# A change to a kernel

A Trainium2 kernel in Tile. Each change is traced through the code before it is run; then its result is given, and at the end why.

## The inputs

From the reference program:

~~~python
D_MODEL = 1024
BATCH = 1
SEQ = 512
DEPTH = 2
GRID_W = 64
CTX_LEN = 256
HEAD_DIM = 64
D_FF = 4 * D_MODEL
NORM_EPS = 1e-6
ROPE_BASE = 10000.0
NEG_INF = -1e30
GROUP_W = D_MODEL // 4
D_MIX = 4 * GROUP_W
NA_HEADS = GROUP_W // HEAD_DIM
WIN_H = 8
WIN_W = 16
NA_QBLK_W = 16
NA_KSPAN_W = 32
SWA_HEADS = GROUP_W // HEAD_DIM
SWA_KV_HEADS = 2
SWA_WINDOW = 128
SWA_BLOCK = 128
MLA_HEADS = 4
MLA_Q_LORA = 256
MLA_KV_LORA = 128
MLA_NOPE = 64
MLA_ROPE = 32
MLA_V = GROUP_W // MLA_HEADS
MLA_BLOCK = 128
SSD_INNER = GROUP_W
SSD_HEAD_DIM = 64
SSD_HEADS = SSD_INNER // SSD_HEAD_DIM
SSD_GROUPS = 2
SSD_STATE = 128
SSD_CONV = 5
SSD_CHUNK = 128
SSD_CONV_CH = SSD_INNER + 2 * SSD_GROUPS * SSD_STATE
NA_IN = 3 * NA_HEADS * HEAD_DIM
SWA_IN = (SWA_HEADS + 2 * SWA_KV_HEADS) * HEAD_DIM
MLA_IN = MLA_Q_LORA + MLA_KV_LORA + MLA_ROPE
SSD_IN = SSD_INNER + SSD_CONV_CH + 2 * SSD_HEADS
N_IN = NA_IN + SWA_IN + MLA_IN + SSD_IN
kernel_name = "hybrid_parallel_groups_dit_block"
~~~

The reference program's inputs, by name, type and shape:

~~~text
x: float32 [1, 512, 1024]
c: float32 [1, 1024]
ctx: float32 [1, 256, 1024]
c_ctx: float32 [1024]
w_mod: float32 [2, 1024, 6144]
b_mod: float32 [2, 6144]
g_norm1: float32 [2, 1024]
w_in: float32 [2, 1024, 2728]
na_rpb: float32 [2, 4, 15, 31]
swa_sink: float32 [2, 4]
mla_g_q: float32 [2, 256]
mla_g_kv: float32 [2, 128]
mla_w_uq: float32 [2, 256, 384]
mla_w_ukv: float32 [2, 128, 512]
ssd_conv_w: float32 [2, 5, 768]
ssd_conv_b: float32 [2, 768]
ssd_dt_bias: float32 [2, 2, 4]
ssd_a_log: float32 [2, 2, 4]
ssd_d: float32 [2, 4]
ssd_g_norm: float32 [2, 256]
w_out: float32 [2, 1024, 1024]
g_norm2: float32 [2, 1024]
w_mlp1: float32 [2, 1024, 4096]
w_mlp2: float32 [2, 4096, 1024]
g_final: float32 [1024]
~~~

## The kernel

This version passes the check below. Parts that the changes do not touch are left out, as marked.

~~~python
from contextlib import ExitStack
import concourse.bass as bass
import concourse.tile as tile
from concourse import mybir
from concourse._compat import with_exitstack
F32 = mybir.dt.float32
F32R = mybir.dt.float32r
I32 = mybir.dt.int32
AF = mybir.ActivationFunctionType
ALU = mybir.AluOpType
AX = mybir.AxisListType
P = 128
KD = 8
SEQ = 512
CTX = 256
T = SEQ + CTX
DEPTH = 2
EPS = 1e-6
BIG = 1e30
GW = 64
GH = 8
IN_BLOCKS = (
    [("xbc", i, 1952 + 128 * i) for i in range(6)]
    + [("z", i, 1696 + 128 * i) for i in range(2)]
    + [("cq", i, 1280 + 128 * i) for i in range(2)]
    + [("ckv", 0, 1536)]
    + [("sq", i, 768 + 128 * i) for i in range(2)]
    + [("sk", 0, 1024)]
    + [("nq", i, 128 * i) for i in range(2)]
    + [("nk", i, 256 + 128 * i) for i in range(2)]
)
BLK = {(g, i): n for n, (g, i, _) in enumerate(IN_BLOCKS)}
NB = 424
VEC = {}
_at = 0
for _n, _w in (("b_mod", 48), ("g1", 8), ("g2", 8), ("gf", 8), ("g_q", 2), ("g_kv", 1), ("conv_b", 6),
               ("conv_w", 30), ("ssd_g", 2), ("d_skip", 2), ("sink", 4), ("a_log", 8), ("dt_bias", 8)):
    VEC[_n] = (_at, _at + _w)
    _at += _w
NVEC = _at
NU = 39
OS, OM, ON, OD = 0, 2, 4, 6
REUSE = 3
WARM = (0,)
FM = 4
FB = 1
NAHEAD = (2, 4)
PACE = (6, 4, 4)
CON = {}
_at = 0
for _n, _w in (("ident", 128), ("up", 128), ("lo", 128), ("perm_s", 128), ("perm_m", 128), ("band", 384),
               ("krc", 128), ("krs", 128), ("sel", 2)):
    CON[_n] = (_at, _at + _w)
    _at += _w
NCON = _at
@with_exitstack
def kernel_body(ctx: ExitStack, tc: tile.TileContext, D: dict, out: bass.AP, dbg=None):
    nc = tc.nc
    V = nc.vector
    A = nc.scalar
    G = nc.gpsimd
    PE = nc.tensor
    counter = [0]
    def nm(s):
        counter[0] += 1
        return f"{s}_{counter[0]}"
    cp = ctx.enter_context(tc.tile_pool(name="cp", bufs=1))
    wp = ctx.enter_context(tc.tile_pool(name="wp", bufs=3))
    up = ctx.enter_context(tc.tile_pool(name="up", bufs=NU))
    kp = ctx.enter_context(tc.tile_pool(name="kp", bufs=1))
    sp = ctx.enter_context(tc.tile_pool(name="sp", bufs=2))
    ps_s = ctx.enter_context(tc.tile_pool(name="ps_s", bufs=2, space=bass.MemoryType.PSUM))
    ps_t = ctx.enter_context(tc.tile_pool(name="ps_t", bufs=4, space=bass.MemoryType.PSUM))
    def unit(tag, name, dtype=F32):
        if tag == "u":
            return up.tile([P, T], dtype, tag="u", name=name)
        return kp.tile([P, 776], dtype, tag=tag, name=name, bufs={"pr": 4, "pT": 3, "q": 3}[tag])
    def pss():
        return ps_s.tile([P, 1024], F32, tag="s", name=nm("pS"))
    def pst():
        return ps_t.tile([P, 512], F32, tag="t", name=nm("pt"))
    con = cp.tile([P, NCON], F32, tag="con", name="con")
    G.dma_start(con, D["con"])
    cv = {k: con[:, a:b] for k, (a, b) in CON.items()}
    ident = cv["ident"]
    ones = cp.tile([P, P], F32, tag="ones", name="ones")
    V.memset(ones, 1.0)
    zeros = cp.tile([P, 256], F32, tag="zeros", name="zeros")
    V.memset(zeros, 0.0)
    vecs = []
    for l in range(DEPTH):
        t = cp.tile([P, NVEC], F32, tag=f"vec{l}", name=f"vec{l}")
        G.dma_start(t, D["vec"][l])
        vecs.append({k: t[:, a:b] for k, (a, b) in VEC.items()})
        vecs[l]["conv"] = t[:, VEC["conv_b"][0]:VEC["conv_w"][1]]
    craw = cp.tile([P, KD, 2], F32, tag="craw", name="craw")
    nc.sync.dma_start(craw, D["cT"])
    cact = cp.tile([P, KD, 32], F32, tag="cact", name="cact")
    V.memset(cact, 0.0)
    cth = cp.tile([P, KD, 2], F32, tag="cth", name="cth")
    A.activation(cth, craw, AF.Tanh, scale=0.5)
    V.tensor_scalar(craw, craw, 0.5, None, ALU.mult)
    V.scalar_tensor_tensor(cact[:, :, 0:2], cth, 1.0, craw, ALU.add, ALU.mult)
    mods = [cp.tile([P, 48, 2], F32, tag=f"mod{l}", name=f"mod{l}") for l in range(DEPTH)]
    gsc = [cp.tile([P, 2, KD, 2], F32, tag=f"gsc{l}", name=f"gsc{l}") for l in range(DEPTH)]
    def mod_steps(l):
        steps = []
        for grp in range(1 if l == 0 else 0, 3):
            box = {}
            for k in range(KD):
                def step(grp=grp, k=k, box=box):
                    if k == 0:
                        box["ps"] = pst()
                    ws = []
                    for hf in range(2):
                        w = wp.tile([P, 1024], F32, tag="wr", name=nm("wm"))
                        c0 = grp * 2048 + hf * 1024
                        nc.sync.dma_start(w, D["w_mod"][l, k * P:(k + 1) * P, c0:c0 + 1024])
                        ws.append(w)
                    for g in range(4):
                        PE.matmul(box["ps"][32 * g:32 * g + 32, :], cact[:, k, :],
                                  ws[g // 2][:, (g % 2) * 512:(g % 2) * 512 + 512],
                                  start=k == 0, stop=k == KD - 1)
                    if k == KD - 1:
                        m = unit("q", nm("msb"))
                        A.copy(m[:, 0:512], box["ps"])
                        pt = pst()
                        for t in range(4):
                            PE.transpose(pt[:, t * P:(t + 1) * P], m[:, t * P:(t + 1) * P], ident)
                        dst = mods[l][:, grp * 16:(grp + 1) * 16, :].rearrange("p (g t) r -> p t g r", t=4)
                        src = pt.rearrange("p (t g c) -> p t g c", t=4, c=32)[:, :, :, 0:2]
                        V.tensor_copy(dst, src)
                        mv = mods[l][:, grp * 16:(grp + 1) * 16, :]
                        b = vecs[l]["b_mod"][:, grp * 16:(grp + 1) * 16]
                        V.tensor_tensor(mv, mv, b[:, :, None].to_broadcast([P, 16, 2]), ALU.add)
                        if grp == 0:
                            V.tensor_scalar(gsc[l][:, 0], mods[l][:, 8:16, :], 1.0, None, ALU.add)
                            V.tensor_tensor(gsc[l][:, 0], gsc[l][:, 0],
                                            vecs[l]["g1"][:, :, None].to_broadcast([P, KD, 2]), ALU.mult)
                        if grp == 2:
                            V.tensor_scalar(gsc[l][:, 1], mods[l][:, 32:40, :], 1.0, None, ALU.add)
                            V.tensor_tensor(gsc[l][:, 1], gsc[l][:, 1],
                                            vecs[l]["g2"][:, :, None].to_broadcast([P, KD, 2]), ALU.mult)
                steps.append(step)
        return steps
    def split_w(raw, shape, pool, th, tl, bufs=None):
        kw = {"bufs": bufs} if bufs else {}
        wh = pool.tile(shape, F32R, tag=th, name=nm(th), **kw)
        wl = pool.tile(shape, F32R, tag=tl, name=nm(tl), **kw)
        A.copy(wh, raw)
        V.tensor_tensor(wl, raw, wh.bitcast(F32), ALU.subtract)
        return wh, wl
    def load_w(src, nk):
        raw = wp.tile([P, nk, P], F32, tag="wr", name=nm("wr"))
        nc.sync.dma_start(raw, src)
        return split_w(raw, [P, nk, P], wp, "wh", "wl")
    def segs_of(full):
        return [(0, 0, SEQ), (1, SEQ, CTX)] if full else [(0, 0, SEQ)]
    def dense(src, acts, segs, evac, ks=range(KD), w=None):
        k0, nk = min(ks), max(ks) - min(ks) + 1
        wh, wl = w or load_w(src[:, k0:k0 + nk, :], nk)
        for s, c0, n in segs:
            ps = pst()
            mm = [(wh, 0, k) for k in ks] + [(wl, 0, k) for k in ks] + [(wh, 1, k) for k in ks]
            for i, (w, a, k) in enumerate(mm):
                PE.matmul(ps[:, :n], w[:, k - k0, :], acts[k][a][:, c0:c0 + n],
                          start=i == 0, stop=i == len(mm) - 1)
            evac(s, c0, n, ps[:, :n])
        return wh, wl
    def merge(*gens):
        gens = [[g, 0, n] for g, n in gens]
        while gens:
            g = min(gens, key=lambda x: (x[1] + 0.5) / x[2])
            try:
                next(g[0])
                g[1] += 1
            except StopIteration:
                gens.remove(g)
    def rsqrt_small(y, ss, n, tag):
        u = sp.tile([P, n], F32, tag=tag + "u", name=nm("rsu"))
        V.tensor_scalar(y.bitcast(I32), ss.bitcast(I32), -0.5, 1597463007.0, ALU.mult, ALU.add)
        for _ in range(3):
            V.tensor_tensor(u, y, y, ALU.mult)
            V.scalar_tensor_tensor(u, u, -0.5, ss, ALU.mult, ALU.mult)
            V.scalar_tensor_tensor(y, u, 1.5, y, ALU.add, ALU.mult)
    def rstd_col(sq, width, n_feat):
        nt = width // P
        pst_ = pst()
        for t in range(nt):
            PE.matmul(pst_[:, t:t + 1], sq[:, t * P:(t + 1) * P], ones[:, 0:1], start=True, stop=True)
        ss = sp.tile([P, nt], F32, tag=f"ss{nt}", name=nm("ss"))
        V.tensor_scalar(ss, pst_[:, :nt], 1.0 / n_feat, EPS, ALU.mult, ALU.add)
        rs = sp.tile([P, nt], F32, tag=f"rs{nt}", name=nm("rs"))
        rsqrt_small(rs, ss, nt, f"r{nt}")
        return rs
    def bcast(rs, width):
        nt = width // P
        pb = pss() if width > 512 else pst()
        for t in range(nt):
            PE.matmul(pb[:, t * P:(t + 1) * P], rs[:, t:t + 1].to_broadcast([P, P]), ident, start=True, stop=True)
        return pb
    def rstd_bcast(sq, width, n_feat):
        return bcast(rstd_col(sq, width, n_feat), width)
    def norm_seg(h, c0, n, order, acts, gs=None, shift=None, r=0, final=None):
        cs = slice(c0, c0 + n)
        acc = None
        for d in order:
            q = unit("q", nm("sq"))
            A.activation(q[:, :n], h[d][:, cs], AF.Square)
            if acc is None:
                acc = q
            else:
                G.tensor_tensor(acc[:, :n], acc[:, :n], q[:, :n], ALU.add)
            yield
        rs = rstd_col(acc, n, 1024)
        yield
        pb = bcast(rs, n)
        yield
        if final is not None:
            for d in order:
                final(d, cs, pb[:, :n])
                yield
            return
        if not acts:
            acts.extend((unit("u", nm("ah"), F32R), unit("u", nm("al"), F32R)) for _ in range(KD))
        for d in range(KD):
            t = unit("pr", nm("xn"))
            V.scalar_tensor_tensor(t[:, :n], h[d][:, cs], gs[:, d, r:r + 1], pb[:, :n], ALU.mult, ALU.mult)
            A.activation(acts[d][0][:, cs], t[:, :n], AF.Identity, bias=shift[:, d, r:r + 1])
            V.scalar_tensor_tensor(acts[d][1][:, cs], t[:, :n], shift[:, d, r:r + 1],
                                   acts[d][0][:, cs].bitcast(F32), ALU.add, ALU.subtract)
            yield
    def split_o(o, W):
        ah = unit("u", nm("oh"), F32R)
        al = unit("u", nm("ol"), F32R)
        A.copy(ah[:, :W], o[:, :W])
        V.tensor_tensor(al[:, :W], o[:, :W], ah[:, :W].bitcast(F32), ALU.subtract)
        return ah, al
    def dump(name, a):
        if dbg is not None and name in dbg:
            nc.sync.dma_start(dbg[name], a)
    turn = [0.0, 0.7]
    def evac(dst, src):
        turn[0] += turn[1]
        if turn[0] >= 1.0:
            turn[0] -= 1.0
            A.copy(dst, src)
        else:
            V.tensor_copy(dst, src)
    anchors = []
    LAG = 3
    def behind(fn, lag=LAG):
        if len(anchors) >= lag:
            with tc.issue_after(anchors[-lag]):
                fn()
        else:
            fn()
    def attend(q, k, parts, sinks, vt, put, sgn=-1.0):
        tabs = any(t is not None for _, _, t in parts)
        nkt = sum(n for _, n, _ in parts) // P
        probs = []
        m2 = sp.tile([P, 2], F32, tag="m2", name=nm("m2"), bufs=4)
        s2 = sp.tile([P, 2], F32, tag="s2", name=nm("s2"), bufs=4)
        at, off = [], 0
        for k0, n, tab in parts:
            at.append((0 if off == 0 else 512, off, n, tab))
            off += n
        pss2 = [pss(), pss()]
        mms = [(base + c, k0 + c, min(512, n - c)) for (base, _, n, _), (k0, _, _) in zip(at, parts)
               for c in range(0, n, 512)]
        for to, k0, w in mms:
            for a in range(2):
                PE.matmul(pss2[a][:, to:to + w], q[a], k[a][:, k0:k0 + w], start=True, stop=True)
        for a in range(2):
            ps, pr = pss2[a], unit("pr", nm("pr"))
            mcol = m2[:, a:a + 1]
            if tabs:
                first = BIG if sinks is None else sinks[a]
                for i, (base, o0, n, tab) in enumerate(reversed(at)):
                    V.tensor_tensor_reduce(pr[:, o0:o0 + n], ps[:, base:base + n],
                                           zeros[:, :n] if tab is None else tab[a], -sgn,
                                           first if i == 0 else m2x, ALU.add, ALU.min,
                                           mcol if i == len(at) - 1 else (m2x := sp.tile([P, 1], F32, tag="m2x", name=nm("mx"), bufs=4)))
                src = pr[:, :off]
            else:
                if sgn < 0:
                    V.tensor_reduce(mcol, ps[:, :off], AX.X, ALU.min)
                else:
                    V.tensor_reduce(mcol, ps[:, :off], AX.X, ALU.max, negate=True)
                if sinks is not None:
                    V.tensor_tensor(mcol, mcol, sinks[a], ALU.min)
                src = ps[:, :off]
            A.activation(pr[:, :off], src, AF.Exp, scale=-1.0 if tabs else sgn, bias=mcol, accum_out=s2[:, a:a + 1])
            if sinks is not None:
                e1 = sp.tile([P, 1], F32, tag="e1", name=nm("e1"), bufs=4)
                A.activation(e1, sinks[a], AF.Exp, scale=-1.0, bias=mcol)
                V.tensor_tensor(s2[:, a:a + 1], s2[:, a:a + 1], e1, ALU.add)
            V.reciprocal(s2[:, a:a + 1], s2[:, a:a + 1])
            A.activation(pr[:, :off], pr[:, :off], AF.Copy, scale=s2[:, a:a + 1])
            probs.append(pr)
        pts = []
        for a in range(2):
            pT = unit("pT", nm("pT"))
            for g0 in range(0, nkt, 4):
                n = min(4, nkt - g0)
                pt = pst()
                for i in range(n):
                    PE.transpose(pt[:, i * P:(i + 1) * P], probs[a][:, (g0 + i) * P:(g0 + i + 1) * P], ident)
                evac(pT[:, g0 * P:(g0 + n) * P], pt[:, :n * P])
            pts.append(pT)
        pv = pst()
        for t in range(nkt):
            for a in range(2):
                last_mm = PE.matmul(pv[64 * a:64 * a + 64, :P], vt(a, t), pts[a][:, t * P:(t + 1) * P],
                                    start=t == 0, stop=t == nkt - 1)
        anchors.append(last_mm.ins)
        put(pv[:, :P])
    dp = ctx.enter_context(tc.tile_pool(name="dp", bufs=1, space=bass.MemoryType.DRAM))
    h = []
    HQ = (nc.sync, nc.scalar)
    for d in range(KD):
        t = unit("u", nm("h"))
        HQ[d % len(HQ)].dma_start(t, D["hT"][d * P:(d + 1) * P, :])
        h.append(t)
    todo = mod_steps(0)
    def more(n=1):
        for _ in range(n):
            if todo:
                todo.pop(0)()
    hold_src = [D["hT"][d * P:(d + 1) * P, :] for d in range(KD)]
    acts = []
    def warm(n):
        ps = pst()
        for _ in range(n):
            PE.matmul(ps[:, 0:256], ones, zeros, start=True, stop=True)
    def first_mod(d):
        ps = pst()
        for k in range(KD):
            if k % 3 == 0:
                w = unit("u", nm("wm"))
                nk = min(3, KD - k)
                nc.sync.dma_start(w[:, :nk * 256], D["w_mod0"][d, :, k:k + nk, :].rearrange("p k c -> p (k c)"))
            g = k % 4
            PE.matmul(ps[32 * g:32 * g + 32, 0:256], cact[:, k, :], w[:, (k % 3) * 256:(k % 3) * 256 + 256],
                      start=k < 4, stop=k >= 4)
        m = sp.tile([P, 256], F32, tag="msb", name=nm("msb"), bufs=1)
        A.copy(m, ps[:, 0:256])
        pt = pst()
        for i in range(2):
            PE.matmul(pt[:, 2 * i:2 * i + 2], m[:, i * P:(i + 1) * P], cv["sel"], start=True, stop=True)
        mv = mods[0][:, 0:16, :].rearrange("p (i d) r -> p i d r", i=2)[:, :, d, :]
        b = vecs[0]["b_mod"][:, 0:16].rearrange("p (i d) -> p i d", i=2)[:, :, d]
        V.tensor_tensor(mv, pt[:, 0:4].rearrange("p (i r) -> p i r", i=2), b[:, :, None].to_broadcast([P, 2, 2]),
                        ALU.add)
        V.tensor_scalar(gsc[0][:, 0, d, :], mods[0][:, 8 + d, :], 1.0, vecs[0]["g1"][:, d:d + 1], ALU.add, ALU.mult)
    def first_norm():
        pbs = unit("u", nm("pbs"))
        acc = None
        warm(WARM[0])
        for d in range(KD):
            q = unit("q", nm("sq"))
            A.activation(q[:, :T], h[d], AF.Square)
            if acc is None:
                acc = q
            else:
                V.tensor_tensor(acc[:, :T], acc[:, :T], q[:, :T], ALU.add)
        rs = rstd_col(acc, T, 1024)
        first_mod(0)
        pb = bcast(rs, T)
        for d in range(1, FM):
            first_mod(d)
        A.copy(pbs[:, 0:SEQ], pb[:, 0:SEQ])
        V.tensor_copy(pbs[:, SEQ:T], pb[:, SEQ:T])
        acts.extend((unit("u", nm("ah"), F32R), unit("u", nm("al"), F32R)) for _ in range(KD))
        yield
        gs, shift = gsc[0][:, 0], mods[0][:, 0:8, :]
        for d in range(KD):
            if FB and d + FM < KD:
                first_mod(d + FM)
            for s, c0, n in segs_of(True):
                cs = slice(c0, c0 + n)
                t = unit("pr", nm("xn"))
                V.scalar_tensor_tensor(t[:, :n], h[d][:, cs], gs[:, d, s:s + 1], pbs[:, cs], ALU.mult, ALU.mult)
                A.activation(acts[d][0][:, cs], t[:, :n], AF.Identity, bias=shift[:, d, s:s + 1])
                V.scalar_tensor_tensor(acts[d][1][:, cs], t[:, :n], shift[:, d, s:s + 1],
                                       acts[d][0][:, cs].bitcast(F32), ALU.add, ALU.subtract)
            if not FB and d + FM < KD:
                first_mod(d + FM)
            yield
    rest = first_norm()
    order = ExitStack()
    order.enter_context(tc.manual_schedule(engines={nc.sync.engine}))
    next(rest)
    def transition(block, norm, parts):
        w, before = {}, iter(())
        for pi, part in enumerate(parts):
            order = range(KD) if pi % 2 == 0 else range(KD - 1, -1, -1)
            now = norm(*part, order)
            for i, d in enumerate(order):
                w[d] = block(d, part, w[d] if pi and i < REUSE else None)
                for _ in range((0, 1, 0, 1, 1, 1, 2, 2)[i]):
                    next(before, None)
                if i:
                    next(now)
            for _ in before:
                pass
            next(now)
            before = now
        return before
    for l in range(DEPTH):
        last = l == DEPTH - 1
        vec = vecs[l]
        full = segs_of(True)
        segs = segs_of(not last)
        parts = [(0, 0, 256), (0, 256, 256)] if last else full
        fine = parts if last else [(0, 0, 256), (0, 256, 256), (1, SEQ, CTX)]
        WS = sum(n for _, _, n in segs)
        mod = mods[l]
        oacts = {}
        blocks = {}
        vs = []
        dk = kp.tile([P, 6, 40], F32, tag="dk", name=nm("dk"), bufs=1)
        def vtok(t, c0, n):
            return vs[t // 2][:, (t % 2) * 384 + c0:(t % 2) * 384 + c0 + n]
        two = [pss(), pss()]
        acc = [two[i // 2][:, (i % 2) * 512:(i % 2) * 512 + NB] for i in range(4)]
        slabs = []
        def slab(pc, tiles):
            for kk in range(2):
                k = 2 * pc + kk
                for t in tiles:
                    for x, (a, w) in enumerate(((0, 0), (0, 1), (1, 0))):
                        PE.matmul(acc[t], acts[k][a][:, t * P:(t + 1) * P], slabs[pc][w][:, kk, :],
                                  start=k == 0 and x == 0, stop=k == KD - 1 and x == 2)
        late = 2 if l else 0
        for pc in range(4):
            raw = wp.tile([P, 2, NB], F32, tag="wr", name=nm("br"))
            nc.sync.dma_start(raw, D["w_b"][l, pc])
            slabs.append(split_w(raw, [P, 2, NB], wp, "wh", "wl"))
            for _ in range(PACE[2] if l else 2):
                next(rest, None)
            slab(pc, range(4))
            if pc == late:
                for _ in rest if l else ():
                    pass
                acc.extend(pst()[:, :NB] for _ in range(2))
            if pc >= late:
                slab(pc - late, (4, 5))
        for pc in range(4 - late, 4):
            slab(pc, (4, 5))
        order.close()
        vs.extend(unit("u", nm("vs")) for _ in range(3))
        for t in range(6):
            evac(vtok(t, 0, 384), acc[t][:, 0:384])
            evac(dk[:, t, :], acc[t][:, 384:424])
        vscr = dp.tile([SEQ, 256], F32, tag=f"vscr{l}", name=nm("vscr"))
        for t in range(4):
            G.dma_start(vscr[t * P:(t + 1) * P, :], vtok(t, 0, 256))
        def in_proj(g, i, sg, fn):
            dense(D["w_a"][l, BLK[g, i]], acts, sg, fn)
            more()
        def copy_to(tile_, scale=None, permute=False):
            def fn(s, c0, n, ps):
                dst = tile_[:, c0:c0 + n]
                src = ps
                if permute and s == 0:
                    dst = tile_[:, 0:SEQ].rearrange("p (c r) -> p r c", r=GH)
                    src = ps.rearrange("p (r c) -> p r c", c=GW)
                if scale is None:
                    evac(dst, src)
                else:
                    A.activation(dst, src, AF.Copy, scale=scale)
            return fn
        def proj(g, i):
            blocks[g, i] = unit("u", nm(g))
            in_proj(g, i, segs if g in ("cq", "sq", "nq") else full,
                    copy_to(blocks[g, i], scale={"sq": -0.125, "nq": 0.125}.get(g), permute=g in ("nq", "nk")))
        def small(name):
            return kp.tile([P, 6, 8], F32, tag=name, name=nm(name))
        v0, ab, dt, dta = small("v0"), small("ab"), small("dt"), small("dta")
        w0, w1 = small("w0"), small("w1")
        cumJ, tot, cd, wdt = small("cumJ"), small("tot"), small("cd"), small("wdt")
        def time_steps():
            bias = vec["dt_bias"][:, None, :].to_broadcast([P, 6, 8])
            V.tensor_tensor(v0, dk[:, :, 0:8], bias, ALU.add)
            V.scalar_tensor_tensor(ab, v0, -1.0, v0, ALU.mult, ALU.max)
            A.activation(ab, ab, AF.Exp, scale=-1.0)
            V.tensor_scalar(w0, ab, 2.0, None, ALU.add)
            V.reciprocal(w0, w0)
            V.tensor_tensor(ab, ab, w0, ALU.mult)
            V.tensor_tensor(w0, ab, ab, ALU.mult)
            V.tensor_scalar(w1, w0, 1.0 / 17, None, ALU.mult)
            for c in (15, 13, 11, 9, 7, 5, 3):
                V.scalar_tensor_tensor(w1, w1, 1.0 / c, w0, ALU.add, ALU.mult)
            V.scalar_tensor_tensor(w1, w1, 1.0, ab, ALU.add, ALU.mult)
            V.tensor_scalar(v0, v0, 0.0, None, ALU.max)
            V.scalar_tensor_tensor(dt, w1, 2.0, v0, ALU.mult, ALU.add)
            ea = sp.tile([P, 8], F32, tag="ea", name=nm("ea"))
            A.activation(ea, vec["a_log"], AF.Exp)
            V.scalar_tensor_tensor(dta, dt, -1.0, ea[:, None, :].to_broadcast([P, 6, 8]), ALU.mult, ALU.mult)
            pc = pst()
            for di, tri in enumerate((cv["up"], cv["lo"])):
                PE.matmul(pc[:, 24 * di:24 * di + 24], tri, dta[:, :, 4 * di:4 * di + 4], start=True, stop=True)
            PE.matmul(pc[:, 48:96], ones, dta, start=True, stop=True)
            for di in range(2):
                V.tensor_copy(cumJ[:, :, 4 * di:4 * di + 4], pc[:, 24 * di:24 * di + 24].rearrange("p (t e) -> p t e", e=4))
            V.tensor_copy(tot, pc[:, 48:96].rearrange("p (t e) -> p t e", e=8))
            A.activation(cd, tot, AF.Exp)
            V.tensor_tensor(wdt, tot, cumJ, ALU.subtract)
            A.activation(wdt, wdt, AF.Exp)
            V.tensor_tensor(wdt, wdt, dt, ALU.mult)
        xbcT = {}
        hconv = sp.tile([P, 36], F32, tag="hconv", name=nm("hconv"))
        V.tensor_scalar(hconv, vec["conv"], 0.5, None, ALU.mult)
        def conv(i):
            sg = full if i < 4 else segs
            W = sum(n for _, _, n in sg)
            raw = unit("q", nm("raw"))
            for c0, n in ((0, 2), (514, 4), (774, 2)):
                G.memset(raw[:, c0:c0 + n], 0.0)
            def put(s, c0, n, ps):
                evac(raw[:, 2 + 4 * s + c0:2 + 4 * s + c0 + n], ps)
            in_proj("xbc", i, sg, put)
            wc = hconv[:, 6:36].rearrange("p (k i) -> p k i", i=6)[:, :, i]
            n = W + 4 * (len(sg) - 1)
            acc = unit("q", nm("acc"))
            A.activation(acc[:, :n], raw[:, 0:n], AF.Identity, scale=wc[:, 0:1], bias=hconv[:, i:i + 1])
            for kk in range(1, 5):
                V.scalar_tensor_tensor(acc[:, :n], raw[:, kk:kk + n], wc[:, kk:kk + 1], acc[:, :n],
                                       ALU.mult, ALU.add)
            A.activation(raw[:, :n], acc[:, :n], AF.Tanh)
            xt_ = unit("u", nm("xbcT"))
            for s, c0, m in sg:
                V.scalar_tensor_tensor(xt_[:, c0:c0 + m], raw[:, c0 + 4 * s:c0 + 4 * s + m], 1.0,
                                       acc[:, c0 + 4 * s:c0 + 4 * s + m], ALU.add, ALU.mult)
            xbcT[i] = xt_
        zs = {}
        def gate_z(i):
            z = unit("u", nm("z"))
            th = unit("q", nm("zt"))
            def put(s, c0, n, ps):
                A.activation(th[:, c0:c0 + n], ps, AF.Tanh, scale=0.5)
                A.activation(z[:, c0:c0 + n], ps, AF.Copy, scale=0.5)
            in_proj("z", i, segs, put)
            V.scalar_tensor_tensor(z[:, :WS], th[:, :WS], 1.0, z[:, :WS], ALU.add, ALU.mult)
            zs[i] = z
        def ssd():
            order_f, order_b = (4, 5, 0, 1, 2, 3), (5, 4, 3, 2, 1, 0)
            xtok, S = {}, {}
            xu = [unit("u", nm("xtok")) for _ in range(2)]
            box = []
            def piece():
                if not box:
                    su = unit("u", nm("st"))
                    box.extend(su[:, 256 * i:256 * i + 256] for i in range(3))
                return box.pop(0)
            def st(t, g, di, e):
                return S[t, g][:, (2 * di + e) * 64:(2 * di + e) * 64 + 64]
            for t in order_f:
                cs = slice(t * P, (t + 1) * P)
                pt = pst()
                for i in range(4):
                    PE.transpose(pt[:, i * P:(i + 1) * P], xbcT[i][:, cs], ident)
                xk = xu[t // 3][:, (t % 3) * 256:(t % 3) * 256 + 256]
                bk = kp.tile([P, 256], F32, tag="btok", name=nm("btok"), bufs=2)
                A.copy(xk, pt[:, 0:256])
                V.tensor_copy(bk, pt[:, 256:512])
                xw = kp.tile([P, 2, 2, 2, 64], F32, tag="xw", name=nm("xw"))
                for di in range(2):
                    V.tensor_tensor(xw[:, :, di], xk.rearrange("p (g e f) -> p g e f", g=2, e=2),
                                    wdt[:, t, 4 * di:4 * di + 4].rearrange("p (g e) -> p g e", g=2)[:, :, :, None]
                                    .to_broadcast([P, 2, 2, 64]), ALU.mult)
                pn = pst()
                for g in range(2):
                    PE.matmul(pn[:, g * 256:(g + 1) * 256], bk[:, g * P:(g + 1) * P],
                              xw[:, g].rearrange("p d e f -> p (d e f)"), start=True, stop=True)
                xtok[t] = xk
                for g in range(2):
                    S[t, g] = piece()
                    evac(S[t, g], pn[:, g * 256:(g + 1) * 256])
                yield
            for di, order in enumerate((order_f, order_b)):
                for a, b in zip(order[:-1], order[1:-1]):
                    for g in range(2):
                        for e in range(2):
                            dh = 4 * di + 2 * g + e
                            V.scalar_tensor_tensor(st(b, g, di, e), st(a, g, di, e), cd[:, b, dh:dh + 1],
                                                   st(b, g, di, e), ALU.mult, ALU.add)
            before = [dict(zip(order_f[1:], order_f[:-1])), dict(zip(order_b[1:], order_b[:-1]))]
            yield
            ys = [unit("u", nm("y")) for _ in range(2)]
            for t in range(WS // P):
                cs = slice(t * P, (t + 1) * P)
                for g in range(2):
                    pc = pss()
                    BT, CT = xbcT[2 + g], xbcT[4 + g]
                    for di in range(2):
                        for e in range(2):
                            dh = 4 * di + 2 * g + e
                            x = 2 * di + e
                            PE.matmul(pc[:, x * P:(x + 1) * P], dta[:, t, dh:dh + 1].to_broadcast([P, P]),
                                      cv["lo"] if di else cv["up"], start=True, stop=True)
                    PE.matmul(pc[:, 512:640], BT[:, cs], CT[:, cs], start=True, stop=True)
                    ec = unit("q", nm("ec"))[:, 0:512].rearrange("p (x i) -> p x i", x=4)
                    A.activation(ec.rearrange("p x i -> p (x i)"), pc[:, 0:512], AF.Exp)
                    ee = unit("q", nm("ee"))[:, 0:512].rearrange("p (x i) -> p x i", x=4)
                    for di in range(2):
                        for e in range(2):
                            dh = 4 * di + 2 * g + e
                            x = 2 * di + e
                            A.activation(ee[:, x], pc[:, x * P:(x + 1) * P], AF.Relu, scale=-1.0,
                                         bias=cumJ[:, t, dh:dh + 1])
                    A.activation(ee, ee, AF.Exp, scale=-1.0)
                    cb = kp.tile([P, 2, P], F32, tag="cb", name=nm("cb"), bufs=2)
                    V.tensor_tensor(cb, con[:, CON["up"][0]:CON["lo"][1]].rearrange("p (d i) -> p d i", d=2),
                                    pc[:, None, 512:640].to_broadcast([P, 2, P]), ALU.mult)
                    wt = kp.tile([P, 2, P], F32, tag="wt", name=nm("wt"), bufs=2)
                    for di in range(2):
                        for e in range(2):
                            dh = 4 * di + 2 * g + e
                            V.scalar_tensor_tensor(ee[:, 2 * di + e], ee[:, 2 * di + e], dt[:, t, dh:dh + 1], cb[:, di],
                                                   ALU.mult, ALU.mult)
                    V.tensor_tensor(wt, ee[:, 0:2], ee[:, 2:4], ALU.add)
                    V.tensor_tensor(ec, ec, CT[:, None, cs].to_broadcast([P, 4, P]), ALU.mult)
                    py = pst()
                    for e in range(2):
                        hd = 2 * g + e
# ... lines 628 to 651 left out
        def mla():
# ... lines 653 to 659 left out
            G.dma_start(wkv[:, 0:512], D["w_ukv"][l])
            s2_ = unit("q", nm("s2"))
            A.activation(s2_[:, :T], ckv, AF.Square)
            rk = rstd_col(s2_, T, 128)
# ... lines 664 to 680 left out
            krr = kp.tile([P, 6, 32], F32, tag="krr", name=nm("krr"))
            tk = kp.tile([P, 4, 32], F32, tag="tk", name=nm("tk"))
# ... lines 683 to 692 left out
            vm = [unit("u", nm("vm")) for _ in range(2)]
            pk = pss()
            for t in range(6):
                PE.transpose(pk[0:32, t * P:(t + 1) * P], krr[:, t, :], ident)
# ... lines 697 to 699 left out
            for b in range(2):
                for s, c0, n in full:
                    ps = pst()
                    PE.matmul(ps[:, :n], wkv[:, b * P:(b + 1) * P], ckv[:, c0:c0 + n], start=True, stop=True)
                    for e in range(2):
                        evac(kh[2 * b + e][0:64, c0:c0 + n], ps[64 * e:64 * e + 64, :n])
            yield
            for t in range(6):
                ps = pst()
                PE.matmul(ps[:, :256], ckv[:, t * P:(t + 1) * P], wkv[:, 256:512], start=True, stop=True)
                evac(vm[t // 3][:, (t % 3) * 256:(t % 3) * 256 + 256], ps[:, :256])
            yield
            msc = -(96.0 ** -0.5)
            for b in range(3):
                for s, c0, n in segs:
                    ps = pst()
                    for k in range(2):
                        PE.matmul(ps[:, :n], wq[:, k * 384 + b * P:k * 384 + (b + 1) * P], cq[k][:, c0:c0 + n],
# ... lines 718 to 724 left out
                    else:
                        qr, qs = unit("q", nm("qr")), unit("q", nm("qs"))
                        A.activation(qr[:, :SEQ], ps, AF.Copy, scale=msc)
                        pp = pst()
                        PE.matmul(pp, cv["perm_m"], qr[:, :SEQ], start=True, stop=True)
                        V.tensor_tensor(qs[:, :SEQ], pp, sin[:, :SEQ], ALU.mult)
# ... lines 731 to 740 left out
                    def vt(a, t, b=b, j=j):
                        t, hd = t if j < 4 else 4 + t, 2 * b + a
                        return vm[t // 3][:, (t % 3) * 256 + hd * 64:(t % 3) * 256 + hd * 64 + 64]
# ... lines 744 to 748 left out
        def swa_rope():
# ... lines 750 to 752 left out
            for key in (("sq", 0), ("sq", 1), ("sk", 0)):
                x = blocks[key]
                pp = pst()
                PE.matmul(pp, cv["perm_s"], x[:, :SEQ], start=True, stop=True)
                t = unit("q", nm("rt"))
# ... lines 758 to 761 left out
        def swa():
            nsink = sp.tile([P, 4], F32, tag="nsink", name=nm("nsink"))
# ... lines 764 to 777 left out
                    def vt(a, t, tiles=tiles):
                        return vtok(tiles[t], 256 + 64 * a, 64)
# ... lines 780 to 787 left out
        def vnap(j, c0, n):
            if not vnu:
                vnu.extend(unit("u", nm("vnap")) for _ in range(2))
                for i in range(4):
                    G.dma_start(vnap(i, 0, 256), vscr.rearrange("(r j c) f -> j c r f", r=8, j=4)[i])
            return vnu[j // 2][:, (j % 2) * 256 + c0:(j % 2) * 256 + c0 + n]
        tabs = {}
        def na_tables(b):
            for i, (c0, n) in enumerate(((0, 768), (768, 512), (1280, 512))):
                tt = unit("u", nm("tab"))
                nc.sync.dma_start(tt[:, :n], D["na_tab"][l, b, :, c0:c0 + n])
                tabs[b, i] = tt[:, :n].rearrange("p (a k) -> p a k", a=2)
                yield
# ... lines 801 to 813 left out
                    def vt(a, t, b=b, tiles=tiles):
                        c0 = (2 * b + a) * 64
                        return vnap(tiles[t], c0, 64) if tiles[t] < 4 else vtok(tiles[t], c0, 64)
                    def put(ps, on=on, j=j, cs=cs):
                        if j < 4:
                            dst = on[:, 0:SEQ].rearrange("p (r c) -> p c r", c=GW)[:, 16 * j:16 * j + 16, :]
                            evac(dst, ps.rearrange("p (c r) -> p c r", r=GH))
                        else:
                            evac(on[:, cs], ps)
# ... lines 823 to 827 left out
        def calls(*fns):
            for f in fns:
                behind(f)
                yield
        KA, KB = (0, 1, 2, 3), (4, 5, 6, 7)
        h = [None] * KD
        hold = hold_src
        def out_block(d, part, s, c0, n, ks, w=None):
            if h[d] is None:
                h[d] = unit("u", nm("h"))
            src = h[d][:, c0:c0 + n]
            if part == 0:
                old = unit("pT", nm("old"))
                nc.sync.dma_start(old[:, :n], hold[d][:, c0:c0 + n])
                src = old[:, :n]
            def add(s, c0, n, ps):
                V.scalar_tensor_tensor(h[d][:, c0:c0 + n], ps, mod[:, 16 + d, s:s + 1], src, ALU.mult, ALU.add)
            return dense(D["w_out"][l, d], oacts, [(s, c0, n)], add, ks, w)
        def pj(*keys):
            return [lambda k=k: proj(*k) for k in keys]
# ... lines 848 to 873 left out
        def norm2(s, c0, n, order):
            return norm_seg(h, c0, n, order, nacts, gsc[l][:, 1], mod[:, 24:32, :], s)
        rest = transition(lambda d, p, w: out_block(d, 1, *p, KB, w), norm2, fine)
        if not last:
            todo = mod_steps(l + 1)
            hscr = dp.tile([KD * P, SEQ], F32, tag="hscr", name=nm("hscr"))
            hold_src = [hscr[d * P:(d + 1) * P, :] for d in range(KD)]
        def up_block(qd, f, sg, out=None, w=None):
            hh, hl = out or (unit("u", nm("hh"), F32R), unit("pT" if f == KD - 1 else "u", nm("hl"), F32R))
            def act(s, c0, n, ps):
                r, r2 = unit("q", nm("r")), unit("pr", nm("r2"))
                A.activation(r[:, :n], ps, AF.Relu)
                A.activation(hh[:, c0:c0 + n], r[:, :n], AF.Square)
                V.tensor_tensor(r2[:, :n], r[:, :n], r[:, :n], ALU.mult)
                V.tensor_tensor(hl[:, c0:c0 + n], r2[:, :n], hh[:, c0:c0 + n].bitcast(F32), ALU.subtract)
            w = dense(D["w_mlp1"][l, qd * KD + f], nacts, sg, act, w=w)
            return (hh, hl), w
        def down_block(qd, d, hid, sg, w=None):
            def add(s, c0, n, ps):
                V.scalar_tensor_tensor(h[d][:, c0:c0 + n], ps, mod[:, 40 + d, s:s + 1], h[d][:, c0:c0 + n],
                                       ALU.mult, ALU.add)
            w = dense(D["w_mlp2"][l, qd, d], hid, sg, add, w=w)
            if qd == 3 and not last and sg[0][0] == 0:
                cs = slice(sg[0][1], sg[0][1] + sg[0][2])
                nc.scalar.dma_start(hold_src[d][:, cs], h[d][:, cs])
            return w
# ... lines 900 to 920 left out
            def final(d, cs, pb):
                o = unit("q", nm("fin"))
                n = cs.stop - cs.start
                V.scalar_tensor_tensor(o[:, :n], h[d][:, cs], vec["gf"][:, d:d + 1], pb, ALU.mult, ALU.mult)
                nc.sync.dma_start(out[d * P:(d + 1) * P, cs], o[:, :n])
            def norm1(s, c0, n, order):
                return norm_seg(h, c0, n, order, None, final=final)
        else:
            def norm1(s, c0, n, order):
                return norm_seg(h, c0, n, order, acts, gsc[l + 1][:, 0], mods[l + 1][:, 0:8, :], s)
# ... lines 931 to 933 left out
def _layout(inp):
# ... lines 935 to 938 left out
    D = {}
    D["hT"] = c_(np.concatenate([g["x"][0].T, g["ctx"][0].T], axis=1))
    cc = np.stack([g["c"][0], g["c_ctx"]], axis=1)
    D["cT"] = c_(cc.reshape(KD, P, 2).transpose(1, 0, 2))
# ... lines 943 to 952 left out
    bc = np.concatenate([np.arange(512, 768), np.arange(1152, 1280), np.arange(2720, 2728), np.arange(1664, 1696)])
    wb = w_in[:, :, bc].reshape(DEPTH, 4, 2, P, NB)
    D["w_b"] = c_(wb.transpose(0, 1, 3, 2, 4))
    uq = np.concatenate([np.arange(96 * h, 96 * h + 64) for h in range(4)] +
# ... lines 957 to 968 left out
    def put(l, name, a):
        lo, hi = VEC[name]
        vec[l, :, lo:hi] = a
# ... lines 972 to 987 left out
    def cput(name, a):
        lo, hi = CON[name]
        con[:, lo:hi] = a
# ... lines 991 to 1001 left out
    def rope(dim):
        nf = dim // 4
        inv = (1.0 / (f(10000.0) ** (np.arange(nf, dtype=f) / f(nf)))).astype(f)
        tok = np.arange(SEQ)
        pos = np.stack([(tok // GW).astype(f), (tok % GW).astype(f)])
        d = np.arange(dim)
        half, w = d // (dim // 2), d % (dim // 2)
        ang = pos[half].astype(f) * inv[w % nf][:, None]
        return np.cos(ang).astype(f), (np.sin(ang) * np.where(w < nf, -1, 1)[:, None]).astype(f)
    c, s = rope(64)
    D["rope_s"] = c_(np.stack([np.tile(c, (2, 1)), np.tile(s, (2, 1))], axis=1))
    c, s = rope(32)
    D["rope_m"] = c_(np.stack([np.tile(c, (4, 1)), np.tile(s, (4, 1))], axis=1))
# ... lines 1015 to 1029 left out
def kernel(**inputs):
# ... lines 1031 to 1036 left out
    D = {k: nc.dram_tensor(f"in_{k}_dram", a.shape, F32, kind="ExternalInput").ap() for k, a in arrays.items()}
    out = nc.dram_tensor("out_0_dram", (1024, SEQ), F32, kind="ExternalOutput").ap()
# ... lines 1039 to 1043 left out
~~~

## The check

Each version is built for the chip and then run in the instruction-level simulator with its race detector on. The run must end, and the outputs must be finite and agree with the reference within bounds. A version can fail by a data race, a semaphore race, a deadlock, NaN or inf, wrong values, a read of memory that it has not written, or a refusal by the build. The simulator fills memory that was never written with NaN and refuses most reads of bytes that still belong to an earlier tile. Tile gives a tile its slot at its first write; tiles of one tag take their slots in the order in which the code first writes them, while other ready work may be reordered; a deadlock over slots is found when the kernel is built.

## Change 1, to the kernel above

~~~diff
--- before.py
+++ after.py
@@ -69,14 +69,14 @@
     up = ctx.enter_context(tc.tile_pool(name="up", bufs=NU))
     kp = ctx.enter_context(tc.tile_pool(name="kp", bufs=1))
     sp = ctx.enter_context(tc.tile_pool(name="sp", bufs=2))
-    ps_s = ctx.enter_context(tc.tile_pool(name="ps_s", bufs=2, space=bass.MemoryType.PSUM))
+    ps_s = ctx.enter_context(tc.tile_pool(name="ps_s", bufs=1, space=bass.MemoryType.PSUM))
     ps_t = ctx.enter_context(tc.tile_pool(name="ps_t", bufs=4, space=bass.MemoryType.PSUM))
     def unit(tag, name, dtype=F32):
         if tag == "u":
             return up.tile([P, T], dtype, tag="u", name=name)
         return kp.tile([P, 776], dtype, tag=tag, name=name, bufs={"pr": 4, "pT": 3, "q": 3}[tag])
     def pss():
-        return ps_s.tile([P, 1024], F32, tag="s", name=nm("pS"))
+        return ps_s.tile([P, 2048], F32, tag="s", name=nm("pS"))[:, 0:1024]
     def pst():
         return ps_t.tile([P, 512], F32, tag="t", name=nm("pt"))
     con = cp.tile([P, NCON], F32, tag="con", name="con")
@@ -265,7 +265,8 @@
         for k0, n, tab in parts:
             at.append((0 if off == 0 else 512, off, n, tab))
             off += n
-        pss2 = [pss(), pss()]
+        two = ps_s.tile([P, 2048], F32, tag="s", name=nm("pS2"))
+        pss2 = [two[:, 0:1024], two[:, 1024:2048]]
         mms = [(base + c, k0 + c, min(512, n - c)) for (base, _, n, _), (k0, _, _) in zip(at, parts)
                for c in range(0, n, 512)]
         for to, k0, w in mms:
@@ -422,8 +423,8 @@
         dk = kp.tile([P, 6, 40], F32, tag="dk", name=nm("dk"), bufs=1)
         def vtok(t, c0, n):
             return vs[t // 2][:, (t % 2) * 384 + c0:(t % 2) * 384 + c0 + n]
-        two = [pss(), pss()]
-        acc = [two[i // 2][:, (i % 2) * 512:(i % 2) * 512 + NB] for i in range(4)]
+        two = [ps_s.tile([P, 2048], F32, tag="s", name=nm("pB"))]
+        acc = [two[0][:, 512 * i:512 * i + NB] for i in range(4)]
         slabs = []
         def slab(pc, tiles):
             for kk in range(2):
~~~

### Trace

1. Hunks in order.
 - `ps_s` goes from `bufs=2` to `bufs=1`.
 - `pss()` now makes a `[P, 2048]` F32 tile of tag "s" and returns columns 0:1024.
 - `attend` replaces two `pss()` calls by one `[P, 2048]` tile, split at column 1024.
 - The B projection replaces two tiles by one, with `acc[i]` at `512 * i`.

2. PSUM space. A `[P, 2048]` F32 tile is 8192 bytes per partition, or 4 banks. `ps_s` therefore holds 1 × 4 banks and `ps_t` holds 4 × 1 bank, giving 8 of 8. The old sum was 2 × 2 + 4 = 8. It fits exactly.

3. Does any matmul in `attend` cross a bank? The second half starts at byte 4096, a bank edge. `at` bases are 0 or 512, and `mms` steps by 512 with `min(512, n - c)`. One part of 768 keys gives to=0, w=512 and to=512, w=256. For a=1 these land at absolute columns 1024 and 1536, in banks 2 and 3. A second part starts at base 512, in bank 1 or 3. Every output stays in one bank, and each matmul has `start=True, stop=True`, so clearing one bank's bits harms no open sum.

4. Readers in `attend`: `ps[:, base:base + n]` and `ps[:, :off]` take `ps = pss2[a]`, so a=0 reads banks 0-1 and a=1 reads banks 2-3. Could PE write bank 2 while V reads bank 0? Those are different banks, and the Trainium skill's PSUM page puts a collision at one bank and quadrant only. Same-bank pairs inside the tile are data dependencies that Tile orders. The columns read are those the `mms` list wrote, with the same local offsets as before.

5. B projection. Old `acc`: i=0 was two[0] column 0, i=1 two[0] 512, i=2 two[1] 0, i=3 two[1] 512. New starts are 0, 512, 1024 and 1536, each with width `NB` = 424, ending at 424, 936, 1448 and 1960. Each group owns one bank, so the `start` for `k == 0 and x == 0` of one tile clears no bits of another. `acc[4]` and `acc[5]` are still separate `pst()` tiles. The list `two` has one element and only `two[0]` is named.

6. Does one slot make a cycle around the B projection? For l=0, `next(rest)` runs `first_norm` to its first yield. Inside it `pb = bcast(rs, T)` takes the slot, and `A.copy(pbs[:, 0:SEQ], pb...)` and `V.tensor_copy(pbs[:, SEQ:T], pb...)` are its last readers. Both precede the yield, and the intervening `first_mod` calls use only `pst()`. The first slab matmul then takes the slot. Later `next(rest)` calls read `pbs`, an SBUF tile, and use `first_mod`, so nothing asks for "s" while `acc` is open.

7. For l=1, `rest` is the `norm1` generator running between slabs. It reaches `bcast(rs, n)` with n from `segs_of(True)` or `fine`: 512 or 256. `width > 512` is false, so it uses `pst()`. The `acc` tile is evacuated by the six `evac` pairs before any later "s" writer in code order. That closes the case of an open accumulator waiting for itself.

8. Within one `attend`, is a second "s" tile first-written before the last reader of `two`? After the scores the code calls only `pst()`; `put` and `vt` in the printed parts use no `pss()`. There is no yield in `attend`, so a merged generator cannot slip in. Previously it took two "s" tiles.

9. `ssd` takes `pc = pss()` per (t, g). Columns 0:512 are read by `ec` and the Relu lines, and 512:640 by `cb`, all before the printed part ends, with no yield between. The g=1 tile waits for the release of g=0, whose readers stand earlier in code. They need `q` slots, and the holders of these also precede. This costs overlap only. The first 640 columns are written before those reads.

10. `mla` has `pk = pss()`, whose readers lie in omitted lines 697-699; other wide `bcast` calls may lie in omitted parts of `mla` and `ssd`. Whether two such tiles overlap there is not visible. In print, `pk` is followed by `pst()` work before the next yield.

11. Is the new return value usable? `pss()` now gives a slice. Callers index it as `pc[:, None, 512:640]`, `pb[:, 0:SEQ]` and `pk[0:32, ...]`. Slices are already indexed with None in `vec["dt_bias"][:, None, :]`, so the form is sound. Partitions and dtype are unchanged.

12. Weighing. No fault appears in print. The riskiest access is the B projection's 4-bank accumulator while `rest` runs; it is closed by `pb = pss() if width > 512 else pst()` with n at most 512, and by the `pbs` copies for l=0. What remains is a possible slot cycle in omitted lines. The forecast is that the check is met, with less overlap between score tiles.

Verdict before the run: it passes the check (chance of passing: 90 in 100).

### Result

The version passed the check.

## Why change 1 passed

A near version deadlocked:

~~~text
DeadlockException: Deadlock detected!
Tile pt_87_371 (needed by I-373, InstMatmult from kernel.py::437) is waiting for a slot of tag 't' of pool 'ps_t' (bufs=2); all of that tag's slots are held by pt_66_279, pt_67_280.
Tile wh_116_547 (needed by I-549, InstTensorCopy from kernel.py::150) is waiting for a slot of tag 'wh' of pool 'wp' (bufs=3); all of that tag's slots are held by wh_109_489, wh_69_283, wh_90_387.
Tile wm_145_698 (needed by I-699, InstDMACopy from kernel.py::118) is waiting for a slot of tag 'wr' of pool 'wp' (bufs=3); all of that tag's slots are held by br_115_545, wm_144_696, wr_138_637.
[cut]
~~~

From that version to this one:

~~~diff
--- before.py
+++ after.py
@@ -71,5 +71,5 @@
     sp = ctx.enter_context(tc.tile_pool(name="sp", bufs=2))
     ps_s = ctx.enter_context(tc.tile_pool(name="ps_s", bufs=1, space=bass.MemoryType.PSUM))
-    ps_t = ctx.enter_context(tc.tile_pool(name="ps_t", bufs=2, space=bass.MemoryType.PSUM))
+    ps_t = ctx.enter_context(tc.tile_pool(name="ps_t", bufs=4, space=bass.MemoryType.PSUM))
     def unit(tag, name, dtype=F32):
         if tag == "u":
@@ -77,5 +77,5 @@
         return kp.tile([P, 776], dtype, tag=tag, name=name, bufs={"pr": 4, "pT": 3, "q": 3}[tag])
     def pss():
-        return ps_s.tile([P, 1024], F32, tag="s", name=nm("pS"))
+        return ps_s.tile([P, 2048], F32, tag="s", name=nm("pS"))[:, 0:1024]
     def pst():
         return ps_t.tile([P, 512], F32, tag="t", name=nm("pt"))
@@ -266,9 +266,6 @@
             at.append((0 if off == 0 else 512, off, n, tab))
             off += n
-        if k[0].shape[0] == 64:
-            two = ps_s.tile([P, 2048], F32, tag="s2", name=nm("pS2"), bufs=1)
-            pss2 = [two[:, 0:1024], two[:, 1024:2048]]
-        else:
-            pss2 = [pss(), pss()]
+        two = ps_s.tile([P, 2048], F32, tag="s", name=nm("pS2"))
+        pss2 = [two[:, 0:1024], two[:, 1024:2048]]
         mms = [(base + c, k0 + c, min(512, n - c)) for (base, _, n, _), (k0, _, _) in zip(at, parts)
                for c in range(0, n, 512)]
@@ -427,6 +424,6 @@
         def vtok(t, c0, n):
             return vs[t // 2][:, (t % 2) * 384 + c0:(t % 2) * 384 + c0 + n]
-        two = [pss(), pst(), pst()]
-        acc = [two[0][:, :NB], two[0][:, 512:512 + NB], two[1][:, :NB], two[2][:, :NB]]
+        two = [ps_s.tile([P, 2048], F32, tag="s", name=nm("pB"))]
+        acc = [two[0][:, 512 * i:512 * i + NB] for i in range(4)]
         slabs = []
         def slab(pc, tiles):
~~~

The easiest place to break is the B projection, where six accumulators stay open until their `evac` calls after the slab loops. This version puts `acc[0]` to `acc[3]` in one tag "s" tile through `acc = [two[0][:, 512 * i:512 * i + NB] for i in range(4)]`, one bank each. Only the two tiles of `acc.extend(pst()[:, :NB] for _ in range(2))` use tag "t". With `ps_t` at `bufs=4`, two slots remain for the `ps` and `pt` of each `first_mod` that `rest` runs in layer 0.

The near version had `ps_t` at `bufs=2` and `two = [pss(), pst(), pst()]`. In layer 0, `slab(pc, range(4))` first writes both of those "t" tiles. Then, with `late` 0, `slab(pc - late, (4, 5))` needs a third, while the first two are released only by `evac` after all the slabs. The message shows this: pt_87_371, needed by a matmul (counted from the diff, the one in `slab`), waits for slots held by pt_66_279 and pt_67_280. The `wh` and `wr` waits are likely consequences.

The rule is from the code and message: a tag's slots must cover the tiles that have to be open at once. Tag "s" needs only one here, since `rest` has read `pb` out into `pbs` before its first yield.

On a chip. No chip run of this version is shown, and a pass in the simulator leaves that open.

The trace in hindsight. The forecast was right. Steps 5 and 6 decided it: each accumulator owns a bank, and in layer 0 nothing asks for another "s" tile while they are open. The trace never counted tag "t", the near version's fault: two accumulators plus at most two `first_mod` tiles against four slots.

Step 7 is false in "evacuated by the six `evac` pairs": four pairs read that tile, and the other two read the separate `pst()` tiles. Step 7 also rests on the left-out call that builds layer 1's `rest`. Steps 9 and 10 lean on left-out lines of `ssd` and `mla`; the passing build settles their open doubt about a slot cycle there.

To carry over. When PSUM accumulators move between pools or a pool's `bufs` changes, count for each tag the tiles still open at each first write, including those of generators advanced between the matmuls, and compare with its slots.
